# A change to a kernel

A Trainium2 kernel in raw Bass. Each change is traced through the code before it is run; then its result is given, and at the end why.

## The inputs

From the reference program:

~~~python
D_MODEL = 1024
BATCH = 1
SEQ = 256
DEPTH = 1
HEAD_DIM = 64
GRID_W = 64
NA_HEADS = 8
NA_KH_MAX = 8
NA_KW = 16
NA_QCB = NA_KW
NA_SPAN = 2 * NA_KW
SW_HEADS = 8
SW_KV_HEADS = 2
SW_WINDOW = 128
SW_BLOCK = 128
T5_BUCKETS = 32
T5_MAX_DIST = 128
FFN_HIDDEN = -(-8 * D_MODEL // (3 * 256)) * 256
A_W = NA_HEADS * HEAD_DIM
B_QW = SW_HEADS * HEAD_DIM
B_KVW = SW_KV_HEADS * HEAD_DIM
IN_WIDTHS = [A_W, A_W, A_W, B_QW, B_KVW, B_KVW, D_MODEL, D_MODEL]
IN_WIDTH = sum(IN_WIDTHS)
IN_SPLITS = list(np.cumsum(IN_WIDTHS)[:-1])
RMS_EPS = 1e-6
NEG_INF = -1e30
CHUNK = 64
MIX_WIDTH = D_MODEL
RET_WIDTH = MIX_WIDTH // 2
RWKV_WIDTH = MIX_WIDTH - RET_WIDTH
RET_HEADS = 4
RET_HEAD_DIM = RET_WIDTH // RET_HEADS
RWKV_HEAD_DIM = 64
RWKV_HEADS = RWKV_WIDTH // RWKV_HEAD_DIM
DECAY_LORA = 64
AAA_LORA = 64
GATE_LORA = 128
RWKV_COLS = 3 * RWKV_WIDTH + DECAY_LORA + AAA_LORA + GATE_LORA
IN_COLS = 4 * RET_WIDTH + RWKV_COLS
N_GROUPS = 4
EXPERTS_PER_GROUP = 8
TOP_K = 2
def setup_inputs(seed=0):
    out = dict(first_inputs(seed))
    for name, value in second_inputs(seed + 1).items():
        if name != "x":
            out[name + "_2"] = value
    return out
def setup_inputs(seed=0):
    import zlib
    import numpy as np
    out = dict(_drawn_inputs(seed))
    spreads = {}
    factors = {'q_norm_a': 3.502,
     'k_norm_a': 3.23,
     'q_norm_b': 4.144,
     'k_norm_b': 4.974,
     'sink_b': 6.514,
     't5_table': 3.097,
     'ret_gn_gain_2': 3.738,
     'rwkv_k_k_2': 3.939,
     'rwkv_gn_gain_2': 7.001,
     'norm2_gain_2': 2.877,
     'b_route_group_2': 8.0,
     'b_route_expert_2': 3.577,
     'final_norm_gain_2': 2.852}
    for name, (base, spread) in spreads.items():
        noise = np.random.default_rng([zlib.crc32(name.encode()), seed]).standard_normal(out[name].shape)
        drawn = base * np.exp(spread * noise) if base else spread * noise
        out[name] = __import__('jax').numpy.asarray(drawn.astype(out[name].dtype))
    for name, factor in factors.items():
        out[name] = (out[name] * factor).astype(out[name].dtype)
    return out
~~~

## The kernel

This version passes the check below. Parts that the changes do not touch are left out, as marked.

~~~python
from contextlib import ExitStack
import numpy as np
import concourse.bass as bass
from concourse import mybir
F32 = mybir.dt.float32
F32R = mybir.dt.float32r
I32 = mybir.dt.int32
ALU = mybir.AluOpType
ACT = mybir.ActivationFunctionType
AX = mybir.AxisListType.X
P = 128
T = 256
NT = T // P
# ... lines 14 to 16 left out
GRID_W = 64
# ... lines 18 to 21 left out
NQKV = 3 * A_W + 512 + 256
FFN = 2816
FFK = FFN // P
# ... lines 25 to 27 left out
RET_H, RET_D = 4, 128
RW_H = 8
CH = 64
NCH = T // CH
# ... lines 32 to 40 left out
SLOT = 4096
# ... lines 42 to 46 left out
    at, out = base, {}
# ... lines 48 to 56 left out
LM = layout(("M", 14 * 1024), ("fT", FTC * 257), ("RT", 2048), ("gap", 498), ("N", 4096), base=B0)
LE = layout(("G", 256), ("Gw", 256), ("GT", 256), ("sg", 512), ("h", 512), ("hT", 512), base=NQ * QUAD)
ARENA = max(L1["end"], LM["end"], LE["end"])
CHUNK = 2048
# ... lines 61 to 64 left out
W_NAT = (L1["nat"][0], L1["nat"][0] + NQKV)
W_PROB, W_PROBT, W_SPARE = (place(L1[n][0]) for n in ("prob", "probT", "spare"))
W_RING = (place(SLOT), place(SLOT + CHUNK), place(LM["M"][0] + CHUNK))
W_FFN = place(LF["end"])
# ... lines 69 to 75 stand in the diff
ROWS = layout(("sink", 8), ("brt", 36), ("ret_gn", 512), ("rw_gn", 512))
def constants():
    c = np.zeros((P, CST["end"]), np.float32)
    def put(name, a):
        lo, hi = CST[name]
        c[:, lo:hi] = np.asarray(a, np.float32).reshape(P, hi - lo)
# ... lines 82 to 92 left out
    put("mAd", (i < p) & (p // 16 == i // 16))
    put("m16T", (p < i) & (p // 32 == i // 32) & (p // 16 != i // 16))
    put("m32T", (p < i) & (p // 64 == i // 64) & (p // 32 != i // 32))
# ... lines 96 to 101 stand in the diff
    half = RET_D // 2
# ... lines 103 to 105 left out
    put("cos", tile(np.cos(ang)))
    put("sin", tile(np.sin(ang)))
# ... lines 108 to 111 left out
    first = dec[:, :P, :].transpose(1, 0, 2).reshape(P, -1)
# ... lines 113 to 125 left out
def plan_fills():
    f = []
    def add(who, *key):
        f.append((key, who))
# ... lines 130 to 161 left out
    for br in range(2):
# ... lines 163 to 185 left out
    for c in RW_ORDER:
        add("dve", "rw", c)
        if c == 6:
            add("act", "rb", 2)
        if c == 3:
            for k in ("z", "za"):
# ... lines 192 to 211 stand in the diff
    add("dve", "bonus")
# ... lines 213 to 234 left out
        for t, par in Y_AFTER.get(c, ()):
# ... lines 236 to 253 left out
RW_ORDER = (6, 2, 3, 0, 1, 4, 5)
# ... lines 255 to 258 left out
def build(nc, A, out):
# ... lines 260 to 266 left out
    last = {index[key] % 8 for key in (("rank", 0), ("rank", 1), ("count",))}
    MB = [b for b in range(8) if b not in last]
    MB += sorted(last)
    with ExitStack() as ctx:
        def sb(name, shape, dt=F32):
            return ctx.enter_context(nc.sbuf_tensor(name, shape, dt))
        def sem(name):
            return ctx.enter_context(nc.semaphore(name))
# ... lines 275 to 288 left out
        cols = sb("cols", [P, COLS["end"]])
        rows = sb("rows", [P, ROWS["end"]])
        lora = sb("lora", [P, 512])
# ... lines 292 to 298 stand in the diff
        psum = ctx.enter_context(nc.psum_tensor("psum", [P, 8, 512], F32))
        def area(lay, name, *shape, of=None):
            lo, hi = lay[name]
# ... lines 302 to 312 left out
        def con(name):
            lo, hi = CST[name]
            return cst[:, lo:hi]
        def colp(name, k=None):
            lo, hi = COLS[name]
            return cols[:, lo:hi] if k is None else cols[:, lo + k:lo + k + 1]
        def row(name):
            lo, hi = ROWS[name]
# ... lines 321 to 329 left out
        negmax, esink, sums = (st[:, 64 + 32 * n:96 + 32 * n] for n in range(3))
# ... lines 331 to 351 left out
        f_r, f_k, f_v = (fT[:, 4 * n:4 * n + 4, 1:257] for n in range(3))
# ... lines 353 to 358 stand in the diff
        rsc = (mslot(3), piece(M0 + 5 * 1024, 4, P))
# ... lines 360 to 367 left out
        AtP, frP = (f[:].rearrange("p (a k) t -> p a k t", a=2) for f in (featL, featT))
        ynat, ytmp = natl["A"], natl["B"]
        S = piece(LM["RT"][0], NCH, 4, 64)
        PC = sb("PC", [P, 4, NCH])
# ... lines 372 to 399 left out
        first_in = sem("first_in")
# ... lines 401 to 407 stand in the diff
        hT_lo = sem("hT_lo")
        filled = sem("psum_filled")
# ... lines 410 to 426 left out
        lerp_ready = sem("lerp_ready")
# ... lines 428 to 433 stand in the diff
        rw_ready = sem("rw_ready")
# ... lines 435 to 443 left out
        quad_in = [[sem(f"quad_in{n}_{k}") for k in range(4)] for n in range(NQ)]
# ... lines 445 to 449 left out
        padded = [sem(f"padded_{n}") for n in ("A", "r")]
# ... lines 451 to 469 left out
        RPB = rpb.shape[1]
        rpb_copies = nc.dram_tensor("rpb_copies", (8, GRID_W, RPB), F32, kind="Internal").ap()
# ... lines 472 to 490 left out
        for u in range(-(-FFK // 4)):
            kn = min(4, FFK - 4 * u)
# ... lines 493 to 507 left out
        for br in range(2):
# ... lines 509 to 521 left out
        def wview(name, part=0, of=None):
            n = uname[name]
# ... lines 524 to 575 stand in the diff
            if step == CHUNK // 2:
                return high[:].rearrange("p (k n) -> p k n", k=k), view, rounded
# ... lines 578 to 584 stand in the diff
        def lo_cols(g, k, lo, n):
            return chunks[g][1](ring_r)[:, k, lo:lo + n]
        def wait_chunk_read(eng, g):
            if chunk_last[g]:
                wait_filled(eng, *chunk_last[g])
            else:
# ... lines 591 to 601 stand in the diff
            eng.wait_ge(emptied[who_of[key]], turn[key] + 1)
        def bank(*key):
            return psum[:, index[key] % 8, :]
        class Steps:
            def __init__(self, eng, s):
                self.eng, self.sem, self.n, self.drains = eng, s, 0, 0
            def link(self, ins):
                ins.then_inc(self.sem, 1)
                self.n += 1
                self.eng.wait_ge(self.sem, self.n)
            def empty(self, who, ins, *key):
                assert who_of[key] == who and turn[key] == self.drains, (key, turn[key], self.drains)
                self.drains += 1
                ins.then_inc(emptied[who], 1)
                self.eng.wait_ge(emptied[who], self.drains)
# ... lines 617 to 625 left out
        def bc(ap, n):
            return ap.unsqueeze(len(ap.shape)).to_broadcast([*ap.shape, n])
        @block.sync
        def _(sp):
            for t in range(NT):
                nc.sync.dma_start(x[:, t, :], A["x"][t * P:(t + 1) * P, :]).then_inc(x_in[t], 16)
            for n, parts in enumerate(units):
# ... lines 633 to 638 left out
                if n == 0:
                    off, k, w, src = parts[0]
                    for h in range(2):
                        cols_ = slice(w // 2 * h, w // 2 * (h + 1))
                        nc.sync.dma_start(piece(off, k, w)[:, :, cols_], src[:, :, cols_]).then_inc((first_in, slot_in[0])[h], 16)
                    continue
                for off, k, w, src in parts:
                    nc.sync.dma_start(piece((n % NSLOT) * SLOT + off, k, w), src).then_inc(slot_in[n % NSLOT], 16)
# ... lines 647 to 657 left out
            def moe_stream(r, first):
                if first:
# ... lines 660 to 664 left out
                    wait_filled(sp, "wo2", 0, 1)
                    load_quad(0, 2, pieces=range(3))
                    wait_filled(sp, "wo2", 1, 0)
                    load_quad(0, 2, pieces=(3,))
                    wait_filled(sp, "wo2", 1, 1)
# ... lines 670 to 693 left out
        def _(pool):
# ... lines 695 to 701 left out
            for h in range(8):
                for half in range(2):
                    src = bass.AP(tensor=rpb_copies.tensor, offset=h * GRID_W * RPB + (5 - half) * 31 + 15,
                                  ap=[[RPB - 1, GRID_W], [31, 6], [1, GRID_W]])
                    nc.gpsimd.dma_start(biasA[64 * half:64 * half + 64, h], src).then_inc(biasA_in, 16)
            wait_emptied(pool, "t5")
            nc.gpsimd.dma_start(t5_copies, tb_sb.unsqueeze(1).to_broadcast([8, P, REL])).then_inc(t5_stored, 16)
# ... lines 709 to 717 stand in the diff
                pool.wait_ge(beside, 2 * n + 1)
# ... lines 719 to 729 left out
            wait_filled(pool, "wo2", 1, 1)
# ... lines 731 to 738 left out
            def link(ins):
                ins.then_inc(share_step, 1)
                steps[0] += 1
                pool.wait_ge(share_step, steps[0])
# ... lines 743 to 749 left out
        def _(pe):
            at = [0]
            def begin(*key):
                n = index[key]
                assert n == at[0], (key, n, at[0])
                at[0] += 1
                if n >= 8:
                    wait_emptied(pe, *fills[n - 8][0])
                return psum[:, n % 8, :]
            def end(ins):
                ins.then_inc(filled, 1)
            mm, tr = nc.tensor.matmul, nc.tensor.transpose
# ... lines 762 to 797 left out
            def project(key, name, c, first=False):
                b = begin(*key).rearrange("p (t n) -> p t n", t=NT)
                g = chunk_of[name, c]
                wait_split(pe, g)
                for t in range(NT):
                    ins = project_tile(b, g, t, first=first)
                end(ins)
# ... lines 805 to 818 left out
            def turn_qk(*names):
                for name in names:
                    s = ("qa", "ka", "qb", "kb").index(name)
                    for t in range(NT):
                        if name == "kb":
                            src = [kdup[:, t, kv, :] for kv in range(2)]
# ... lines 825 to 840 left out
            def scores(i):
                br, t, g = i // 4, i // 2 % 2, i % 2
                banks = [begin("S", i, par).rearrange("p (a k) -> p a k", a=2) for par in range(2)]
# ... lines 844 to 915 left out
            banks = {(t, n): begin("down", t, n) for n in range(2) for t in range(NT)}
# ... lines 917 to 932 left out
            def lora_up(name, lo, sem_, src):
# ... lines 934 to 940 left out
            for c in RW_ORDER:
# ... lines 942 to 944 left out
                if c == 3:
# ... lines 946 to 958 stand in the diff
                               lambda: pe.wait_ge(rot_ready, t + 1))
            for j in range(3):
                b = begin("rs", j)
                for name in ("q", "k"):
                    wait_emptied(pe, "rT", name, 1)
                if j < 2:
                    for a in range(2):
                        ins = mm(b[:, T * a:T * a + T], rkT[:, 2 * j + a, 0:P], rqT[:, 2 * j + a, :], start=True, stop=True)
                else:
# ... lines 968 to 974 stand in the diff
                for a in range(4):
                    for kt in range(t + 1):
                        lhs = rsc[0][:, a, t * P:(t + 1) * P] if kt == 0 else rsc[1][:, a, :]
# ... lines 978 to 984 stand in the diff
                    transposes(("natl", w, t), [src[w][:, k, t * P:(t + 1) * P] for k in range(4)],
                               lambda: pe.wait_ge(rw_ready, 1))
            b = begin("bonus")
# ... lines 988 to 992 left out
            def mat(name):
                lhs, rhs = sides[name]
                for t in range(NT):
                    for par in range(2):
                        b = begin("mat", name, t, par).rearrange("p (i q) -> p i q", i=4)
                        side_r = name in ("Arb", "Ark")
                        pe.wait_ge(padded[side_r], 2)
# ... lines 1000 to 1066 left out
            def outputs(t, par):
                b = begin("Y", t, par)
                for p2 in range(2):
                    wait_emptied(pe, "U", 2 * t + 1, p2)
                    wait_emptied(pe, "mat", "Ark", t, p2)
# ... lines 1072 to 1083 left out
            for c in range(NCH):
                t, ro = c // 2, 64 * (c % 2)
                tok = slice(CH * c, CH * c + CH)
                banks = [begin("U", c, par) for par in range(2)]
# ... lines 1088 to 1127 left out
                project_tile(ahead[c], chunk_of[("wo2", 0), c], 0)
# ... lines 1129 to 1134 left out
                project_tile(ahead[c], chunk_of[("wo2", 0), c], 1, range(DK // 2))
# ... lines 1136 to 1138 left out
                    end(project_tile(ahead[j], chunk_of[("wo2", 0), j], 1, range(DK // 2, DK)))
# ... lines 1140 to 1255 left out
        def _(act):
# ... lines 1257 to 1267 left out
            def root(lo, n, d, k):
                n_roots[0] += 1
                act.wait_ge(var_ready, n_roots[0])
                s = st[:, lo:lo + n]
                fn(s, s, ACT.Sqrt, scale=1.0 / d, bias=eps_col[:, k:k + 1]).then_inc(root_ready, 1)
# ... lines 1273 to 1349 left out
            first = {n: chunk_of[n, 0] for n in (("p1", 5), ("br", 0), ("wo", 0), ("ffn", 0), ("down", 0), ("rw", 3), ("p2", 0),
                                              ("wo2", 0))}
            root(*QK_SUMS[1], HD, 0)
            for i in range(9):
# ... lines 1354 to 1359 left out
                if i < 8:
# ... lines 1361 to 1375 left out
                    wait_filled(act, "p1", u, c)
# ... lines 1377 to 1398 left out
            squares(1, lambda t: wait_emptied(act, "wo", 1, 1))
# ... lines 1400 to 1402 left out
            for u in range(FFK // 2):
                high_part(first["ffn", 0] + 2 * u + 4)
                wait_emptied(act, "gate", u)
# ... lines 1406 to 1414 left out
            squares(2, lambda t: wait_emptied(act, "down", t, 1))
            high_part(first["rw", 3] + 2)
            for n, c in enumerate(RW_ORDER):
# ... lines 1418 to 1424 left out
                if c == 3:
                    for name, dst, bias in (("z", sw, "w0"), ("za", sa, "a0")):
                        for h in range(2):
                            wait_filled(act, name, h)
                            b = bank(name, h).rearrange("p (f t) -> p f t", f=2)
                            a.link(fn(dst[:, 2 * h, :], b[:, 0, :], ACT.Sigmoid, bias=colp(bias, 2 * h)))
                            empty(fn(dst[:, 2 * h + 1, :], b[:, 1, :], ACT.Sigmoid, bias=colp(bias, 2 * h + 1)), name, h)
# ... lines 1432 to 1440 stand in the diff
                    a.link(fn(Ein, Ls, ACT.Exp, scale=-DECAY))
                    fn(Eex, Le, ACT.Exp, scale=-DECAY).then_inc(decay_ready, 1)
            def ret_move(u, c):
                wait_filled(act, "p2", u, c)
                if 2 * u + c + 3 < 8:
                    high_part(first["p2", 0] + 2 * u + c + 3)
                lo = 512 * u + 256 * c
                b = bank("p2", u, c).rearrange("p (t n) -> p t n", t=NT)
                for t in range(NT):
                    ins = fn(retn[:, t, lo:lo + 256], b[:, t, :], ACT.Silu if u == 3 else ACT.Copy, scale=st[:, 4 + t:5 + t])
                    if t == 0:
                        a.link(ins)
                empty(ins, "p2", u, c)
# ... lines 1454 to 1472 stand in the diff
            for t in range(NT):
# ... lines 1474 to 1477 left out
            dst = {"P2": P2, "P4": P4, "P8T": P8T, "T16T": TT, "T32T": TT, "TT": TT, "Z1": Z, "Z2": Z}
# ... lines 1479 to 1516 left out
            squares(3, lambda t: wait_emptied(act, "wo2", 1, 1))
            for t in range(NT):
                wait_emptied(act, "logit", t)
                fn(xn[:, t, :].rearrange("p (k q) -> p k q", k=DK), x[:, t, :].rearrange("p (q k) -> p k q", k=DK), ACT.Copy,
                   scale=st[:, 6 + t:7 + t]).then_inc(xn_ready, 1)
# ... lines 1522 to 1548 left out
        def _(dve):
# ... lines 1550 to 1552 left out
            tt, ts, stt = nc.vector.tensor_tensor, nc.vector.tensor_scalar, nc.vector.scalar_tensor_tensor
            red = nc.vector.tensor_reduce
            roots = [0]
            def root(ins, ap, meanwhile=None):
                ins.then_inc(var_ready, 1)
                roots[0] += 1
                if meanwhile:
                    meanwhile()
                dve.wait_ge(root_ready, roots[0])
                link(nc.vector.reciprocal(ap, ap))
# ... lines 1563 to 1567 left out
            def norm():
                for t in range(NT):
                    ts(xn[:, t, :], x[:, t, :], inverse(0, t), None, ALU.mult).then_inc(xn_ready, 1)
# ... lines 1571 to 1581 left out
            def resid_low(n, j):
                highs[0] += 1
                dve.wait_ge(feat_hi, highs[0])
                v_, high, low = (ffn_v, *ffn_parts) if n == 1 else (featL, featR, featLR)
# ... lines 1586 to 1591 stand in the diff
                for t, h in places:
                    wait_filled(dve, "nt", 0, t, h)
                    gain = bc(colp("norm0")[:, 4 * h:4 * h + 4], P)
# ... lines 1595 to 1601 stand in the diff
                    tt(view(featLR, t, h), view(featL, t, h), view(featR, t, h).bitcast(F32), ALU.subtract).then_inc(feat_lo, 1)
# ... lines 1603 to 1608 left out
            for k, e in enumerate((EPS, 1e-5, 64e-5)):
                nc.vector.memset(eps_col[:, k:k + 1], e).then_inc(eps_ready, 1)
            dve.wait_ge(ident_in, 32)
# ... lines 1612 to 1618 stand in the diff
                sums_of = []
                for u, lo, H in units_:
                    wait_emptied(dve, "p1", u, 0 if u == 4 else 1)
# ... lines 1622 to 1625 left out
                    sums_of.append(s)
                    ins = red(s, tmp[:, :, 0:64 * H].rearrange("p t (h d) -> p t h d", h=H), AX, ALU.add)
# ... lines 1628 to 1634 stand in the diff
                    for t in range(NT):
                        s = s_both[:, t]
                        q3 = nat[:, t, lo:lo + 64 * H].rearrange("p (h d) -> p h d", h=H)
                        if u == 4:
                            dst = kdup[:, t].rearrange("p v (c d) -> p v c d", c=2)
                            tt(dst, q3.unsqueeze(2).to_broadcast([P, 2, 2, 64]), bc(bc(s, 2), 64), ALU.mult)                                .then_inc(qk_ready, 1)
# ... lines 1641 to 1653 stand in the diff
                    wait_filled(dve, "S", i, par)
# ... lines 1655 to 1670 left out
                    ts(m, m, -1.0, None, ALU.mult).then_inc(max_ready, 1)
            def weighted(i):
# ... lines 1673 to 1683 left out
                link(nc.vector.reciprocal(s, s))
                wait_filled(dve, "PV", i)
# ... lines 1686 to 1703 stand in the diff
                        dve.wait_ge(gates_ready, br + 1)
                        g = sig[:, t, 1024 * br + 512 * n:1024 * br + 512 * n + 512]
                        empty(tt(g, g, bank("br", br, n, t), ALU.mult), "br", br, n, t)
# ... lines 1707 to 1745 stand in the diff
                    xs = x[:, t, 512 * n:512 * n + 512]
                    empty(tt(xs, xs, bank("down", t, n), ALU.add), "down", t, n)
            for j in range(4):
# ... lines 1749 to 1758 stand in the diff
            def lerp(c0, n, diff=dtmp):
                cur = fT[:, c0:c0 + n, 1:257]
                link(tt(diff[:, 0:n, :], fT[:, c0:c0 + n, 0:256], cur, ALU.subtract))
                for c in range(n):
                    link(stt(fT[:, c0 + c, 1:257], diff[:, c, :], colp("mu", c0 + c), fT[:, c0 + c, 1:257],
# ... lines 1764 to 1807 stand in the diff
                wait_emptied(dve, "p2", 1, 1)
# ... lines 1809 to 1811 left out
                cos = con("cos")[:, 64 * t:64 * t + 64].unsqueeze(1).to_broadcast([P, 8, 64])
                sin = con("sin")[:, 64 * t:64 * t + 64].unsqueeze(1).to_broadcast([P, 8, 64])
                link(tt(w4[:, 0], x1, cos, ALU.mult))
                link(tt(w4[:, 1], x2, sin, ALU.mult))
                link(tt(w4[:, 2], x1, sin, ALU.mult))
# ... lines 1817 to 1822 stand in the diff
                lo = CST["dec"][0] + 512 * j
                empty(tt(dst, bank("rs", j), cst[:, lo:lo + 512], ALU.mult), "rs", j)
            def head_norm(y, work, H, src, emptied_key, after_mean=None, at_root=None):
# ... lines 1826 to 1837 left out
                    link(ins)
# ... lines 1839 to 1854 stand in the diff
                tt(y, y, retn[:, t, 1536:2048], ALU.mult).then_inc(mixed_ready, 1)
# ... lines 1856 to 1881 left out
            dst = {"P2T": P2T, "P4T": P4T}
            extra = {"Aak": (AakT, "mlt"), "Arb": (ArbT, "mle"), "Ark": (ArkT, "mle")}
            for name, who in INVERSE:
                if who == "dve":
                    for t in range(NT):
                        for par in range(2):
# ... lines 1888 to 1893 left out
                            else:
                                dve.wait_ge(x0_ready, 2 * t + par + 1)
# ... lines 1896 to 1902 stand in the diff
                r = slice(64 * (c % 2), 64 * (c % 2) + 64)
# ... lines 1904 to 1924 left out
            for t in range(NT):
# ... lines 1926 to 1928 left out
                head_norm(y, w, RW_H, y, None, *((first_lows, lambda: low_moved("mT", 1, 0)) if t else ()))
# ... lines 1930 to 1936 stand in the diff
                empty(tt(xs, xs, bank("wo2", n // 2, n % 2).rearrange("p (t n) -> p t n", t=NT), ALU.add), "wo2", n // 2, n % 2)
# ... lines 1938 to 1944 stand in the diff
# ... lines 1945 to 1963 left out
            first_max(one2, m2, lambda: tt(by_group(oh1), one1[:, :, 1:5], bc(chosen, 8), ALU.mult).then_inc(oh1_ready, 1))
# ... lines 1965 to 1975 left out
            nc.vector.reciprocal(w1, w1).then_inc(share_ready, 1)
# ... lines 1977 to 2015 left out
            with dve.If(most > CAP):
                with dve.Fori(1, ROUNDS) as r:
                    with dve.If(most > r * CAP):
                        ts(rank, rank, -float(CAP), None, ALU.add).then_inc(shifted, 1)
# ... lines 2020 to 2030 left out
            for t in range(NT):
                dve.wait_ge(rms_ready, NT * 4 + t + 1)
                s = st[:, 8 + t:9 + t]
                nc.vector.reciprocal(s, s).then_inc(factor_ready, 1)
# ... lines 2035 to 2039 left out
def kernel(**inputs):
# ... lines 2041 to 2044 left out
    two = lambda a: np.concatenate([a[0], a[0]])[:, None]
# ... lines 2046 to 2068 left out
    A = {k: nc.dram_tensor(f"in_{k}", a.shape, F32, kind="ExternalInput").ap() for k, a in arrays.items()}
# ... lines 2070 to 2073 left out
~~~

## The check

Each version is built for the chip and then run in the instruction-level simulator with its race detector on. The run must end, and the outputs must be finite and agree with the reference within bounds. A version can fail by a data race, a semaphore race, a deadlock, NaN or inf, wrong values, a read of memory that it has not written, or a refusal by the build. The simulator fills memory that was never written with NaN and refuses most reads of bytes that still belong to an earlier tile. The race detector takes semaphore waits and drains, with what follows from them, as order. Queue order serves between TensorE's matmuls and transposes, except in the row-tile case below; on another engine it does not order a compute instruction's write after an earlier compute instruction's read, whatever the distance. It also counts as data races, when nothing orders them, two engines on one PSUM bank and 32-partition quadrant, reads included; two matmuls from different row tiles of one tiling mode into one bank and quadrant; and two Pool instructions in which different Q7 cores both read or both write the same 16 partitions, the cores being counted from each operand's start partition. A wait on an engine's compute instruction covers its earlier compute instructions. Most reads of SBUF or PSUM bytes last written under another tensor's name are refused, padding included.

## Change 1, to the kernel above

~~~diff
--- before.py
+++ after.py
@@ -69,7 +69,7 @@
 assert LM["N"] == (W_PROBT[0], W_SPARE[0] + CHUNK) and L1["prob"][0] >= LF["end"] + 3 * CHUNK
 CST = layout(("ident", 128), ("reset", T), ("winm", 64), ("wina", 64), ("slot", CAP), ("desc", 8),
              ("mAdT", 128), ("mAd", 128), ("m16T", 128), ("m32T", 128), ("mlt", 128), ("mle", 128),
-             ("same", 128), ("sel", 2), ("before", 128), ("ones", 128), ("cos", 128), ("sin", 128),
+             ("same", 128), ("pick", 128), ("sel", 2), ("before", 128), ("ones", 128), ("cos", 128), ("sin", 128),
              ("dec", 1536))
 COLS = layout(("norm0", 8), ("norm1", 8), ("norm2", 8), ("norm3", 8), ("qa", 1), ("ka", 1), ("qb", 1), ("kb", 1),
               ("mu", FTC), ("w0", 4), ("a0", 4), ("k_k", 4), ("k_a", 4), ("r_k", 4))
@@ -96,6 +96,7 @@
     put("mlt", (p < i) & (p // 64 == i // 64))
     put("mle", (p <= i) & (p // 64 == i // 64))
     put("same", p // 64 == i // 64)
+    put("pick", (p % 16 == 0) & (p // 16 % 2 == i // 64))
     put("sel", p // 64 == np.arange(2)[None, :])
     put("before", p < i)
     put("ones", np.ones((P, P)))
@@ -192,20 +193,22 @@
                 for b in range(2):
                     add("act", k, b)
         if c == 0:
+            add("act", "ss")
+        if c == 4:
             for b in range(2):
-                add("act", "ss", b)
+                add("dve", "kn", b)
     for u in range(3):
         for c in range(2):
             add("act", "p2", u, c)
+    add("act", "p2", 3, 0)
     for s in ("q", "k"):
         for t in range(NT):
             add("act", "rT", s, t)
     for j in range(3):
         add("dve", "rs", j)
-    add("act", "p2", 3, 0)
+    add("act", "p2", 3, 1)
     for t in range(NT):
         add("dve", "ro", t)
-    add("act", "p2", 3, 1)
     for w in ("A", "B", "K", "V"):
         for t in range(NT):
             add("act", "natl", w, t)
@@ -292,7 +295,7 @@
         gup = sb("gup", [P, 512])
         wr = sb("wr", [P, DK, 36])
         t5b = sb("t5b", [33, 8])
-        st = sb("st", [P, 512])
+        st = sb("st", [P, 256])
         rt = sb("rt", [P, 1024])
         cnt = sb("cnt", [P, 2], I32)
         gain3 = sb("gain3", [P, DK])
@@ -353,6 +356,7 @@
         At, Bt = (piece(LM["RT"][0] + 1024 * n, 4, T) for n in range(2))
         natl = {w: piece(LM["N"][0] + 1024 * n, NT, 512) for n, w in enumerate("ABKV")}
         dtmp, kk, kk2, sw, sa, Ls, Le = (mslot(n) for n in range(7))
+        knorm = kk2[:, 0, :]
         Einv, Ein, Eex, kp, rk, BhT, KhT = sw, Ls, Le, kk2, dtmp, sa, kk2
         retn = piece(M0 + 7 * 1024, NT, 2048)
         rqT, rkT = (piece(M0 + n * 1024, 4, T) for n in (11, 6))
@@ -401,7 +405,7 @@
         slot_in = [sem(f"slot_in{n}") for n in range(NSLOT)]
         down_read = sem("down_read")
         hi_ready = sem("hi_ready")
-        lo_ready = {w: sem(f"lo_ready_{w}") for w in ("dve", "pool")}
+        lo_ready = sem("lo_ready")
         feat_hi = sem("feat_hi")
         feat_lo = sem("feat_lo")
         hT_hi = sem("hT_hi")
@@ -428,6 +432,8 @@
         lora_act = sem("lora_act")
         kk_ready = sem("kk_ready")
         kk2_ready = sem("kk2_ready")
+        kn_ready = sem("kn_ready")
+        kn_first = sem("kn_first")
         scan_ready = sem("scan_ready")
         decay_ready = sem("decay_ready")
         rot_ready = sem("rot_ready")
@@ -524,52 +530,48 @@
             off, k, w, _ = units[n][part]
             return piece((n % NSLOT) * SLOT + off, k, w, of=of)
         chunks, chunk_of, chunk_last = [], {}, []
-        def chunk(name, c, view, hi, last, by):
+        def chunk(name, c, view, hi, last):
             chunk_of[name, c] = len(chunks)
-            chunks.append((name, view, hi, by))
+            chunks.append((name, view, hi))
             chunk_last.append(last)
         def cols256(name, c):
             return lambda of: wview(name, 0, of)[:, :, 256 * c:256 * c + 256]
         ring = (*W_SIG, W_QK, W_SPARE)
         for n in range(9):
             u, c = n // 2, n % 2
-            chunk(("p1", u), c, cols256(("p1", u), c), ring[n % 4], ("p1", u, c), "dve")
+            chunk(("p1", u), c, cols256(("p1", u), c), ring[n % 4], ("p1", u, c))
         for n in range(8):
             u, c = 5 + n // 2, n % 2
-            chunk(("p1", u), c, cols256(("p1", u), c), (W_SPARE, W_NAT)[n % 2], ("p1", u, c), "pool" if n > 1 else "dve")
+            chunk(("p1", u), c, cols256(("p1", u), c), (W_SPARE, W_NAT)[n % 2], ("p1", u, c))
         ring = (W_SPARE, W_NAT, W_QK, W_PROB)
         for br in range(2):
             for c in range(2):
                 chunk(("br", br), c, lambda of, br=br, c=c: wview(("br", br), 0, of)[:, :, 512 * c:512 * c + 512], ring[2 * br + c],
-                      ("br", br, c, 1), "pool")
+                      ("br", br, c, 1))
         ring = (W_SPARE, W_NAT, W_FFN, W_PROB)
         for n in range(4):
-            chunk(("wo", n // 2), n % 2, cols256(("wo", n // 2), n % 2), ring[n], ("wo", n // 2, n % 2), "pool")
+            chunk(("wo", n // 2), n % 2, cols256(("wo", n // 2), n % 2), ring[n], ("wo", n // 2, n % 2))
         ring = (W_FFN, W_PROBT, W_PROB, W_SPARE)
         for n in range(FFK):
             u, c = n // 2, n % 2
-            chunk(("ffn", u), c, lambda of, u=u, c=c: wview(("ffn", u), c, of), ring[n % 4], (("gate", "up")[c], u),
-                  "pool" if n < 4 else "dve")
+            chunk(("ffn", u), c, lambda of, u=u, c=c: wview(("ffn", u), c, of), ring[n % 4], (("gate", "up")[c], u))
         for n in range(FFK // 2):
             chunk(("down", n // 2), n % 2, lambda of, n=n: wview(("down", n // 2), 0, of)[:, 2 * (n % 2):2 * (n % 2) + 2, :],
                   ring[(FFK + n) % 4],
-                  ("down", 1, 1) if n == FFK // 2 - 1 else None, "dve")
+                  ("down", 1, 1) if n == FFK // 2 - 1 else None)
         ring = (W_PROBT, W_SPARE, W_FFN)
         for n, c in enumerate(RW_ORDER):
-            chunk(("rw", c // 2), c % 2, cols256(("rw", c // 2), c % 2), ring[n % 3], ("rw", c), "dve" if n < 2 else "pool")
+            chunk(("rw", c // 2), c % 2, cols256(("rw", c // 2), c % 2), ring[n % 3], ("rw", c))
         for n in range(8):
-            chunk(("p2", n // 2), n % 2, cols256(("p2", n // 2), n % 2), ring[(n + len(RW_ORDER)) % 3], ("p2", n // 2, n % 2),
-                  "pool")
+            chunk(("p2", n // 2), n % 2, cols256(("p2", n // 2), n % 2), ring[(n + len(RW_ORDER)) % 3], ("p2", n // 2, n % 2))
         for n in range(4):
-            chunk(("wo2", n // 2), n % 2, cols256(("wo2", n // 2), n % 2), W_RING[n % 3], ("wo2", n // 2, n % 2), "dve")
-        before, lo_level, taken, made = [], [], {}, {"dve": 0, "pool": 0}
-        for g, (_, _, hi, by) in enumerate(chunks):
+            chunk(("wo2", n // 2), n % 2, cols256(("wo2", n // 2), n % 2), W_RING[n % 3], ("wo2", n // 2, n % 2))
+        before, taken = [], {}
+        for g, (_, _, hi) in enumerate(chunks):
             before.append(taken.get(hi))
             taken[hi] = g
-            made[by] += 1
-            lo_level.append(made[by])
         def hi_view(g):
-            _, view, hi, _ = chunks[g]
+            _, view, hi = chunks[g]
             view, rounded, high = view(arena), view(ring_r), hi_r[hi]
             k, n = view.shape[1], view.shape[2]
             step = hi[1] - hi[0]
@@ -578,7 +580,7 @@
             high = high[:].rearrange("p (a r) -> p a r", a=2)[:, :, 0:CHUNK // 2].rearrange("p a (k n) -> p a k n", n=n)
             return [high] + [w.rearrange("p (a k) n -> p a k n", a=2) for w in (view, rounded)]
         def hi_cols(g, k, lo, n):
-            _, view, hi, _ = chunks[g]
+            _, view, hi = chunks[g]
             at_ = k * view(arena).shape[2] + lo
             at_ = hi[at_ // (CHUNK // 2)] - hi[0] + at_ % (CHUNK // 2)
             return hi_r[hi][:, at_:at_ + n]
@@ -591,11 +593,7 @@
                 name, c = next(key for key, n in chunk_of.items() if n == g)
                 eng.wait_ge(down_read, 2 * name[1] + c + 1)
         def wait_split(eng, g):
-            eng.wait_ge(lo_ready[chunks[g][3]], lo_level[g])
-        def low_part(eng, tensor_tensor, g):
-            eng.wait_ge(hi_ready, g + 1)
-            high, view, low = hi_view(g)
-            tensor_tensor(low, view, high.bitcast(F32), ALU.subtract).then_inc(lo_ready[chunks[g][3]], 1)
+            eng.wait_ge(lo_ready, g + 1)
         def wait_filled(eng, *key):
             eng.wait_ge(filled, index[key] + 1)
         def wait_emptied(eng, *key):
@@ -709,9 +707,6 @@
             pool.wait_ge(t5_stored, 16)
             src = bass.AP(tensor=t5_copies.tensor, offset=P - 1, ap=[[REL - 1, P], [P * REL, 8], [1, EXT]])
             nc.gpsimd.dma_start(biasB, src).then_inc(biasB_in, 16)
-            for g, c in enumerate(chunks):
-                if c[3] == "pool":
-                    low_part(pool, nc.gpsimd.tensor_tensor, g)
             wait_filled(pool, "p2", 3, 1)
             for n, f in enumerate((AtP, frP)):
                 nc.gpsimd.memset(f[64:128, 0], 0.0).then_inc(beside, 1)
@@ -946,13 +941,29 @@
                     lora_up("z", 0, lora_act, tanh_w[:])
                     lora_up("za", 64, lerp_ready, fT[64:128, 12, 1:257])
                 if c == 0:
-                    for h in range(2):
-                        b = begin("ss", h)
-                        pe.wait_ge(kk2_ready, 1)
-                        end(mm(b, con("same"), kk2[:, 2 * h:2 * h + 2, :].rearrange("p a b -> p (a b)"), start=True, stop=True))
+                    b = begin("ss")
+                    pe.wait_ge(kk2_ready, 1)
+                    for f in range(4):
+                        ins = mm(b[32 * f:32 * f + 32, 0:T], con("same")[:, 0:P:4], kk2[:, f, :], start=True, stop=True,
+                                 skip_group_check=True)
+                    end(ins)
+                if c == 4:
+                    banks = [begin("kn", h).rearrange("p (f t) -> p f t", f=2) for h in range(2)]
+                    pe.wait_ge(kn_ready, 1)
+                    for f in range(2):
+                        if f:
+                            pe.wait_ge(kn_first, 2)
+                        for h in range(2):
+                            r = slice(32 * (2 * h + f), 32 * (2 * h + f) + 32)
+                            ins = mm(banks[h][:, f, :], con("pick")[r], knorm[r], start=True, stop=True)
+                            if f:
+                                end(ins)
+                            else:
+                                ins.then_inc(kn_first, 1)
             for u in range(3):
                 for c in range(2):
                     project(("p2", u, c), ("p2", u), c)
+            project(("p2", 3, 0), ("p2", 3), 0)
             for s, name in enumerate(("q", "k")):
                 for t in range(NT):
                     transposes(("rT", name, t), [retn[:, t, 512 * s + P * k:512 * s + P * (k + 1)] for k in range(4)],
@@ -968,7 +979,7 @@
                     for a in range(4):
                         ins = mm(b[:, P * a:P * a + P], rkT[:, a, P:T], rqT[:, a, P:T], start=True, stop=True)
                 end(ins)
-            project(("p2", 3, 0), ("p2", 3), 0)
+            project(("p2", 3, 1), ("p2", 3), 1)
             for t in range(NT):
                 b = begin("ro", t)
                 wait_emptied(pe, "rs", 2 * t if t else 1)
@@ -978,7 +989,6 @@
                         ins = mm(b[:, P * a:P * a + P], lhs, retn[:, kt, 1024 + P * a:1024 + P * (a + 1)],
                                  start=kt == 0, stop=kt == t)
                 end(ins)
-            project(("p2", 3, 1), ("p2", 3), 1)
             src = {"A": At, "B": BhT, "K": KhT, "V": f_v}
             for w in "ABKV":
                 for t in range(NT):
@@ -1432,9 +1442,8 @@
                     act.wait_ge(kk_ready, 1)
                     fn(kk2, kk, ACT.Square).then_inc(kk2_ready, 1)
                 if c == 0:
-                    for h in range(2):
-                        wait_filled(act, "ss", h)
-                        empty(fn(kk2[:, 2 * h:2 * h + 2, :].rearrange("p a b -> p (a b)"), bank("ss", h), ACT.Sqrt), "ss", h)
+                    wait_filled(act, "ss")
+                    empty(fn(knorm, bank("ss")[:, 0:T], ACT.Sqrt), "ss")
                 if c == 1:
                     act.wait_ge(scan_ready, 1)
                     a.link(fn(Einv, Ls, ACT.Exp, scale=DECAY))
@@ -1454,19 +1463,19 @@
             for u in range(3):
                 for c in range(2):
                     ret_move(u, c)
+            ret_move(3, 0)
             for name, dst in (("q", rqT), ("k", rkT)):
                 for t in range(NT):
                     wait_filled(act, "rT", name, t)
                     empty(fn(dst[:, :, t * P:(t + 1) * P], bank("rT", name, t).rearrange("p (k q) -> p k q", k=4), ACT.Copy),
                           "rT", name, t)
-            ret_move(3, 0)
-            for t in range(NT):
-                root(48, RET_H, RET_D, 1)
             ret_move(3, 1)
             for w in "ABKV":
                 for t in range(NT):
                     wait_filled(act, "natl", w, t)
                     empty(fn(natl[w][:, t, :], bank("natl", w, t), ACT.Copy), "natl", w, t)
+                if w in "BV":
+                    root(48, RET_H, RET_D, 1)
             for par in range(2):
                 r = slice(64 * par, 64 * par + 64)
                 fn(frP[r, par], f_r[r], ACT.Copy).then_inc(padded[1], 1)
@@ -1586,6 +1595,10 @@
                 cols_ = slice(2 * j, 2 * j + 2)
                 tt(low[:, cols_, :], v_[:, cols_, :], high[:, cols_, :].bitcast(F32), ALU.subtract).then_inc(feat_lo, 1)
             highs = [0]
+            def low_part(g):
+                dve.wait_ge(hi_ready, g + 1)
+                high, view, low = hi_view(g)
+                tt(low, view, high.bitcast(F32), ALU.subtract).then_inc(lo_ready, 1)
             def norm_T(*weights):
                 places = [(t, h) for t in range(NT) for h in range(2)]
                 view = lambda f, t, h: f[:, 4 * h:4 * h + 4, t * P:(t + 1) * P]
@@ -1595,7 +1608,7 @@
                     empty(tt(view(featL, t, h), bank("nt", 0, t, h).rearrange("p (k q) -> p k q", k=4), gain, ALU.mult),
                           "nt", 0, t, h)
                 for g in weights:
-                    low_part(dve, tt, g)
+                    low_part(g)
                 for t, h in places:
                     highs[0] += 1
                     dve.wait_ge(feat_hi, highs[0])
@@ -1612,7 +1625,7 @@
             norm()
             norm_T(0)
             for g in range(1, 6):
-                low_part(dve, tt, g)
+                low_part(g)
             tmp = area(L1, "prob", 4, 512)[:, 0:2, :]
             for units_, (s_lo, s_n), lows in zip((((0, 0, 8), (1, 512, 8)), ((3, 1536, 8), (4, 2048, 2))), QK_SUMS, ((6, 7), ())):
                 at = s_lo
@@ -1628,7 +1641,7 @@
                     if at < s_lo + s_n:
                         link(ins)
                         for g in lows:
-                            low_part(dve, tt, g)
+                            low_part(g)
                 root(ins, st[:, s_lo:s_lo + s_n])
                 for u, lo, H in units_:
                     s_both = sums_of.pop(0)
@@ -1641,13 +1654,13 @@
                         else:
                             tt(q3, q3, bc(s, 64), ALU.mult).then_inc(qk_ready, 1)
                 if lows:
-                    low_part(dve, tt, 8)
+                    low_part(8)
                     dve.wait_ge(params_in, PARAMS_IN)
                     dve.wait_ge(biasA_in, 16 * 16)
                     flat = biasA.rearrange("p h j k -> p (h j) k")
                     link(tt(flat, flat, con("winm").unsqueeze(1).to_broadcast([P, 48, 64]), ALU.mult))
                     link(tt(flat, flat, con("wina").unsqueeze(1).to_broadcast([P, 48, 64]), ALU.add))
-            low_part(dve, tt, chunk_of[("p1", 5), 0])
+            low_part(chunk_of[("p1", 5), 0])
             def softmax_in(i):
                 br, t, g = i // 4, i // 2 % 2, i % 2
                 for par in range(2):
@@ -1686,18 +1699,20 @@
                 dst = xn[:, t, 512 * br + 256 * g:512 * br + 256 * g + 256].rearrange("p (a b d) -> p a b d", a=2, b=2)
                 empty(tt(dst, bank("PV", i)[:, 0:256].rearrange("p (a b d) -> p a b d", a=2, b=2),
                          bc(s.rearrange("p (b a) -> p a b", b=2), 64), ALU.mult), "PV", i)
+            first = {n: chunk_of[n, 0] for n in (("p1", 5), ("br", 0), ("wo", 0), ("ffn", 0), ("down", 0), ("rw", 3), ("p2", 0))}
             for i in range(9):
                 if i == 4:
                     dve.wait_ge(biasB_in, 16)
                 if i < 8:
                     softmax_in(i)
-                if i == 0:
-                    low_part(dve, tt, chunk_of[("p1", 5), 1])
+                    low_part(first["p1", 5] + i + 1)
                 if i >= 1:
                     weighted(i - 1)
+            low_part(first["br", 0] + 1)
             for br in range(2):
                 if br == 1:
                     low_moved("oT", 1, 1)
+                    low_part(first["br", 0] + 3)
                 for n in range(2):
                     for t in range(NT):
                         wait_filled(dve, "br", br, n, t)
@@ -1707,39 +1722,49 @@
                         if br:
                             ya = sig[:, t, 512 * n:512 * n + 512]
                             tt(ya, ya, g, ALU.add).then_inc(y_ready, 1)
+                    if br:
+                        low_part(first["wo", 0] + n)
+                    elif n == 0:
+                        low_part(first["br", 0] + 2)
             for h in range(2):
                 for t in range(NT):
                     low_moved("yT", t, h)
-            first = {n: chunk_of[n, 0] for n in (("ffn", 0), ("down", 0), ("rw", 3))}
+            low_part(first["wo", 0] + 2)
             for n in range(4):
                 wait_filled(dve, "wo", n // 2, n % 2)
                 xs = x[:, :, 256 * n:256 * n + 256]
                 empty(tt(xs, xs, bank("wo", n // 2, n % 2).rearrange("p (t n) -> p t n", t=NT), ALU.add), "wo", n // 2, n % 2)
+                if n == 0:
+                    low_part(first["wo", 0] + 3)
                 if n >= 2:
                     resid_low(1, n - 2)
                 if n:
                     resid_gain(1, n - 1)
+                if n >= 2:
+                    low_part(first["ffn", 0] + n - 2)
             resid_gain(1, 3)
             for j in range(2, 4):
                 resid_low(1, j)
             diagonals(1)
+            for n in range(2, 4):
+                low_part(first["ffn", 0] + n)
             rows2 = inv_rows.unsqueeze(1).to_broadcast([P, 2, T])
             wait_emptied(dve, "rb", 1)
             for u in range(FFK // 2):
                 wait_filled(dve, "gate", u)
                 empty(tt(silu_t[:, u % 2, :].rearrange("p (f t) -> p f t", f=2), bank("gate", u).rearrange("p (f t) -> p f t", f=2),
                          rows2, ALU.mult), "gate", u)
-                low_part(dve, tt, first["ffn", 0] + 2 * u + 4)
+                low_part(first["ffn", 0] + 2 * u + 4)
                 wait_filled(dve, "up", u)
                 dve.wait_ge(silu_done, u + 1)
                 h = hTl[:, 2 * u:2 * u + 2, :]
                 empty(tt(h.rearrange("p f t -> p (f t)"), silu_t[:, u % 2, :], bank("up", u), ALU.mult), "up", u)
                 tt(h, h, rows2, ALU.mult).then_inc(h_scaled, 1)
-                low_part(dve, tt, first["ffn", 0] + 2 * u + 5)
+                low_part(first["ffn", 0] + 2 * u + 5)
                 dve.wait_ge(hT_hi, u + 1)
                 tt(hT_parts[1][:, 2 * u:2 * u + 2, :], h, hT_parts[0][:, 2 * u:2 * u + 2, :].bitcast(F32), ALU.subtract).then_inc(hT_lo, 1)
             for g in range(first["down", 0] + 4, first["rw", 3] + 1):
-                low_part(dve, tt, g)
+                low_part(g)
             for n in range(2):
                 for t in range(NT):
                     wait_filled(dve, "down", t, n)
@@ -1749,10 +1774,9 @@
                 resid_gain(2, j)
             for j in range(4):
                 resid_low(2, j)
-            low_part(dve, tt, first["rw", 3] + 1)
+            low_part(first["rw", 3] + 1)
             link(nc.vector.memset(fT[:, :, 0:1], 0.0))
             diagonals(2)
-            wait_emptied(dve, "rb", 2)
             def rw_move(c):
                 wait_filled(dve, "rw", c)
                 empty(tt(fT[:, 2 * c:2 * c + 2, 1:257], bank("rw", c).rearrange("p (f t) -> p f t", f=2), rows2, ALU.mult), "rw", c)
@@ -1764,44 +1788,57 @@
                              ALU.mult, ALU.add))
             def percol(name):
                 return bc(colp(name), T)
+            low_part(first["rw", 3] + 2)
+            wait_emptied(dve, "rb", 2)
             rw_move(6)
             lerp(12, 2)
             dve.sem_inc(lerp_ready, 1)
+            low_part(first["rw", 3] + 3)
             rw_move(2)
+            low_part(first["rw", 3] + 4)
             rw_move(3)
             lerp(4, 4)
             tt(kk, f_k, percol("k_k"), ALU.mult).then_inc(kk_ready, 1)
+            low_part(first["rw", 3] + 5)
             wait_emptied(dve, "z", 1)
             for c in range(4):
                 link(nc.vector.tensor_tensor_scan(Ls[:, c, :], con("reset"), sw[:, c, :], 0.0, ALU.mult, ALU.add))
             tt(Le, Ls, sw, ALU.subtract).then_inc(scan_ready, 1)
             rw_move(0)
+            low_part(first["rw", 3] + 6)
+            wait_emptied(dve, "ss")
+            link(ts(knorm, knorm, 1e-12, None, ALU.max))
+            nc.vector.reciprocal(knorm, knorm).then_inc(kn_ready, 1)
             wait_emptied(dve, "za", 1)
             for c in range(4):
                 link(ts(dtmp[:, c, :], sa[:, c, :], 1.0, colp("k_a", c), ALU.subtract, ALU.mult))
-            wait_emptied(dve, "ss", 1)
-            link(ts(kk2, kk2, 1e-12, None, ALU.max))
-            link(nc.vector.reciprocal(kk2, kk2))
-            link(tt(kk, kk, kk2, ALU.mult))
+            rw_move(1)
+            low_part(first["p2", 0])
+            rw_move(4)
+            for h in range(2):
+                wait_filled(dve, "kn", h)
+                ks = kk[:, 2 * h:2 * h + 2, :]
+                empty(tt(ks, ks, bank("kn", h).rearrange("p (f t) -> p f t", f=2), ALU.mult), "kn", h)
             link(stt(kp, dtmp, 1.0, f_k, ALU.add, ALU.mult))
             link(tt(sa, kk, sa, ALU.mult))
-            rw_move(1)
+            low_part(first["p2", 0] + 1)
+            rw_move(5)
             lerp(0, 4)
-            link(tt(rk, f_r, kp, ALU.mult))
-            link(tt(rk, rk, percol("r_k"), ALU.mult))
+            for c in range(4):
+                link(stt(rk[:, c, :], f_r[:, c, :], colp("r_k", c), kp[:, c, :], ALU.mult, ALU.mult))
+            low_part(first["p2", 0] + 2)
             dve.wait_ge(decay_ready, 1)
             link(nc.vector.tensor_copy(PC[:], Ein.rearrange("p f (c s) -> p f c s", c=NCH)[:, :, :, CH - 1]))
             link(stt(At, kk, -1.0, Eex, ALU.mult, ALU.mult))
+            low_part(first["p2", 0] + 3)
             link(tt(Bt, sa, Einv, ALU.mult))
             link(tt(f_k, kp, Einv, ALU.mult))
             link(tt(f_r, f_r, Ein, ALU.mult))
+            low_part(first["p2", 0] + 4)
             for dst, src in ((BhT, Bt), (KhT, f_k)):
-                for c in range(4):
-                    ins = tt(dst[:, c, :].rearrange("p (c s) -> p c s", c=NCH), src[:, c, :].rearrange("p (c s) -> p c s", c=NCH),
-                             bc(PC[:, c, :], CH), ALU.mult)
-                    link(ins)
-            rw_move(4)
-            rw_move(5)
+                by_chunk = lambda ap: ap.rearrange("p f (c s) -> p f c s", c=NCH)
+                link(tt(by_chunk(dst), by_chunk(src), bc(PC[:], CH), ALU.mult))
+            low_part(first["p2", 0] + 5)
             lerp(8, 4, kk)
             dve.sem_inc(rw_ready, 1)
             for t in range(NT):
@@ -1817,6 +1854,7 @@
                 link(tt(w4[:, 3], x2, cos, ALU.mult))
                 link(tt(x1, w4[:, 0], w4[:, 1], ALU.subtract))
                 tt(x2, w4[:, 2], w4[:, 3], ALU.add).then_inc(rot_ready, 1)
+                low_part(first["p2", 0] + 6 + t)
             for j in range(3):
                 wait_filled(dve, "rs", j)
                 dst = (rsc[0][:, 2 * j:2 * j + 2, :] if j < 2 else rsc[1]).rearrange("p a b -> p (a b)")
@@ -1839,16 +1877,16 @@
                 link(tt(work, y, y, ALU.mult))
                 root(red(q, per(work), AX, ALU.add), q, at_root)
                 link(tt(per(y), per(y), bc(q, d), ALU.mult))
+            wait_filled(dve, "p2", 3, 1)
+            for par in range(2):
+                r = slice(64 * par, 64 * par + 64)
+                nc.vector.tensor_copy(AtP[r, par], At[r]).then_inc(padded[0], 1)
             dve.wait_ge(rot_ready, NT)
             for t in range(NT):
                 wait_filled(dve, "ro", t)
                 y = xn[:, t, 0:512]
                 head_norm(y, xn[:, t, 512:1024], RET_H, bank("ro", t), ("ro", t))
                 link(tt(y, y, row("ret_gn"), ALU.mult))
-            wait_filled(dve, "p2", 3, 1)
-            for par in range(2):
-                r = slice(64 * par, 64 * par + 64)
-                nc.vector.tensor_copy(AtP[r, par], At[r]).then_inc(padded[0], 1)
             wait_emptied(dve, "p2", 3, 1)
             for t in range(NT):
                 y = xn[:, t, 0:512]
@@ -1896,7 +1934,7 @@
                                 empty(tt(flat(X), flat(X), bank(*key), ALU.add), *key)
                 if name == "X2":
                     for n in range(2):
-                        low_part(dve, tt, chunk_of[("wo2", 0), n])
+                        low_part(chunk_of[("wo2", 0), n])
                 for e in INV_EXTRA.get(name, ()):
                     mat(e, extra[e])
             for c in range(NCH):
@@ -1930,7 +1968,7 @@
                 link(tt(y, y, gnat[:, t, :], ALU.mult))
                 tt(xn[:, t, 512:1024], y, bonus_v[:, t, :], ALU.add).then_inc(mixed_ready, 1)
             low_moved("mT", 1, 1)
-            low_part(dve, tt, chunk_of[("wo2", 1), 0])
+            low_part(chunk_of[("wo2", 1), 0])
             for n in range(4):
                 wait_filled(dve, "wo2", n // 2, n % 2)
                 xs = x[:, :, 256 * n:256 * n + 256]
@@ -1938,7 +1976,7 @@
                 if n:
                     resid_gain(3, n - 1)
                 if n == 0:
-                    low_part(dve, tt, chunk_of[("wo2", 1), 1])
+                    low_part(chunk_of[("wo2", 1), 1])
             resid_gain(3, 3)
             flat5 = lambda m: m.rearrange("p t g e -> p (t g) e")
             link(nc.vector.memset(lg[:, :, 0, 0:4], NEG))
~~~

### Trace

1. Hunks in order.
- CST gains ("pick", 128), with a `put`.
- `plan_fills`: "ss" becomes one fill; "kn" 0/1 (dve) follow rw 4; p2 3 0 moves before rT, and p2 3 1 before ro.
- `st` goes from 512 to 256 columns; `knorm = kk2[:, 0, :]`.
- `lo_ready` becomes one semaphore; `kn_ready` and `kn_first` are new; `chunk` loses `by`; Pool's low-part loop is removed.
- PE: ss becomes four column tiles, kn becomes four 32-row matmuls, and the projections are reordered.
- ACT: one ss sqrt; the ret roots move to after natl B and V.
- DVE: all low parts, kn scaling, fused rk, 4-D PC multiply, earlier AtP copies, earlier rw_move(4)/(5).

2. Does DVE make low parts in exact chunk order? `wait_split` waits `lo_ready >= g+1`, so order is essential. Numbers: p1 0..16, br 17..20, wo 21..24, ffn 25..46, down 47..57, rw 58..64, p2 65..72, wo2 73..76.
- Start: 0, 1..5, 6 and 7, 8, 9. The loop `first["p1", 5] + i + 1` gives 10..17. Then br+1 = 18, after n == 0 comes 19, br == 1 gives 20, n = 0, 1 give 21, 22.
- Then 23, 24, then n = 2, 3 give 25, 26, then 27, 28. The u loop gives 29, 30 at u=0, 39, 40 at u=5, 49, 50 at u=10. The range 51..58 follows.
- Then 59, 60, 61, 62, 63, 64, then 65..70, and the rotation gives 71, 72. wo2 gives 73, 74, 75, 76.
No gap or repeat, so one counter with a single writer is sound.

3. Do PE fills match the plan? The plan gives rw 0, ss, rw 1, rw 4, kn 0, kn 1, rw 5. PE projects rw c, then runs the `c == 0` or `c == 4` block: identical. Then p2 00..21, 30, rT q0 q1 k0 k1, rs 0..2, p2 31, ro 0, 1, natl; PE agrees. DVE drains rw 1, rw 4, kn 0, kn 1, rw 5. ACT drains ss, seven p2, rT, p2 31, natl. The `assert turn[key]` is met.

4. Bank waits (n-8): kn 0 and kn 1 wait for z 0 and z 1, rw 5 for za 0, p2 00 for za 1, p2 10 for ss, p2 21 and 30 for kn 0 and 1, ro 0 and 1 for rT q0 and q1. All are drained without needing the waiting fill.

5. ss values. lhsT is `con("same")[:, 0:P:4]`, 128×32, and output row 32f+m sums head 0 of block f for m<16 (4m<64), head 1 otherwise. All 128 rows are written. Outputs start at 0/32/64/96, legal column tiles; the Trainium skill's PSUM page says different quadrants have separate zero regions, so four starts do not disturb each other. ACT waits for filled ss, after all four reads of kk2, before writing knorm over kk2 block 0. That ordering holds.

6. kn values. `pick` is 1 where p%16==0 and (p//16)%2 == i//64. For rows 32q..32q+31 the only ones are at 32q for i<64 and 32q+16 for i≥64: head 0 and head 1 of block q=2h+f. Bank h, columns f, matches `kk[:, 2h:2h+2]`. knorm is at most 1e12, so 0·knorm stays zero. Operands both start at row 32q.

7. Row tiles: bank kn 0 gets row tile 0 then 32, bank kn 1 gets 64 then 96. Is queue order the only thing between them? For f=1, `pe.wait_ge(kn_first, 2)` precedes both, and both f=0 matmuls increment it. The pair with the same f uses different banks. The second start clears bits only, and the f=0 result is complete. `end` fires for h=0 then h=1, agreeing with the indices.

8. knorm hazards. DVE waits emptied ss, links the max, and reciprocal increments `kn_ready`, on which PE waits. kp (also kk2) is written only after filled kn 1, which covers every PE read. `empty` waits between the kk writes and `tt(sa, kk, sa)`. dtmp gets the k_a factor, is read by the linked kp, and only then is reused by lerp(0,4) and rk.

9. Values after that: stt rk = (f_r·r_k)·kp, as before. rw_move(0) and (1) precede lerp(0,4), and 4, 5 precede lerp(8,4,kk); kk's last reader, At, is linked. `bc(PC[:], CH)` is [P,4,NCH,CH]; three free dims appear already in the kdup multiply. KhT overwrites kp after f_k has read it.

10. Blocking between DVE low parts and ACT highs, p2 side: 68 needs ret_move(0,0), hence p2 00, whose low 65 is done. 69 needs p2 01 and 70 needs p2 10. 71 needs ret_move(1,1), already required by `wait_emptied(dve, "p2", 1, 1)`; 72 needs ret_move(2,0), low 69. No cycle. The rw highs are left out; ring predecessors of 61..67 are rw 6, 2, 3, 0, 1, 4, 5, and each low follows its fill's availability, so nothing printed closes a circle.

11. Attention and wo side: low 25 sits before DVE drains wo 1 1, while ACT's `squares(1, ...)` waits for that drain. If ACT made high 25 after squares, it would hang. Lines 1377 to 1398 and 1400 to 1402 are left out, so this cannot be decided. Its slot's prior chunk 23 (wo 1 0) is filled by then, so the early place is possible.

12. Roots: DVE ro 0 waits for a root that ACT runs after natl B. natl A0..B1 need banks from rT k0, k1, rs 0, rs 1, all drained. The second root follows V1, whose bank needs ro 1. The emptying lines inside head_norm are left out; it passes `("ro", t)` in, and the source must be consumed before squaring y, hence before that root. With this the chain advances.

13. AtP lies in featL. The copies wait for filled p2 3 1, the last projection from it, and Pool's memsets keep their wait on the same fill. At is complete. natl writes W_PROBT and W_SPARE only after natl fills, later on PE than p2 3 1, which itself waited for DVE's low 72. No overlap is unordered.

14. Space falls: +128 words of cst, -256 of st. Printed st columns reach 160. Left-out uses above 255 cannot be seen. `pick` comes in with cst, and the only printed loads wait is DVE's `params_in`, long before kn_ready. Removing Pool's loop drops only subtracts, and every printed reader now waits on the single semaphore.

15. Weighing: no printed fault was met. The riskiest new access is the second row tile's write into each kn bank, closed by `pe.wait_ge(kn_first, 2)`. What remains is the unseen ACT order of high parts around squares(1). The forecast is that the version passes.

Verdict before the run: it passes the check (chance of passing: 80 in 100).

### Result

The version passed the check. It also gave the right result on a Trainium2 chip.

## Why change 1 passed

A near version failed with a data race:

~~~text
PsumBankConflict: PSUM bank conflict (core 0): PE WRITE(psum) and the earlier PE WRITE(psum) both use PSUM bank 1, partitions 0-31, and nothing orders them: the earlier instruction is PE instruction #3060 and engine PE is only synchronized with PE instructions through #2963. PSUM collision: two Tensor Engine matmuls from different row tiles (stationary operands at SBUF partitions 0 and 32, tiling mode 32x128) write the same PSUM bank quadrant (partitions 0-127 and 0-127) without ordering. The PE array runs different row tiles of one tiling mode concurrently; on trn2 this is NRT error 1004 (PSUM_COLLISION) at 4 or more fp32 columns per matmul and silently wrong sums at 1-2 columns.
[cut]
~~~

From that version to this one:

~~~diff
--- before.py
+++ after.py
@@ -434,4 +434,5 @@
         kk2_ready = sem("kk2_ready")
         kn_ready = sem("kn_ready")
+        kn_first = sem("kn_first")
         scan_ready = sem("scan_ready")
         decay_ready = sem("decay_ready")
@@ -948,11 +949,16 @@
                     end(ins)
                 if c == 4:
-                    for h in range(2):
-                        b = begin("kn", h).rearrange("p (f t) -> p f t", f=2)
-                        pe.wait_ge(kn_ready, 1)
-                        for f in range(2):
+                    banks = [begin("kn", h).rearrange("p (f t) -> p f t", f=2) for h in range(2)]
+                    pe.wait_ge(kn_ready, 1)
+                    for f in range(2):
+                        if f:
+                            pe.wait_ge(kn_first, 2)
+                        for h in range(2):
                             r = slice(32 * (2 * h + f), 32 * (2 * h + f) + 32)
-                            ins = mm(b[:, f, :], con("pick")[r], knorm[r], start=True, stop=True)
-                        end(ins)
+                            ins = mm(banks[h][:, f, :], con("pick")[r], knorm[r], start=True, stop=True)
+                            if f:
+                                end(ins)
+                            else:
+                                ins.then_inc(kn_first, 1)
             for u in range(3):
                 for c in range(2):
~~~

The riskiest place is the pair of matmuls that fill one "kn" bank. In bank h the slice `r` starts at partition 64h for f=0 and 64h+32 for f=1. The two therefore use different row tiles of one tiling mode, yet both write partitions 0-127 of the same bank. The different column halves `banks[h][:, f, :]` do not separate them.

The rule comes from the task's check, the message and the PSUM page: such writes need an order that queue order does not give. `pe.wait_ge(kn_first, 2)` supplies it. Both f=0 matmuls carry `ins.then_inc(kn_first, 1)`, so both are complete before either f=1 matmul starts. Matmuls of equal f write different banks and may overlap.

The near version issued f=0 and f=1 back to back with no wait. Its message names stationary operands "at SBUF partitions 0 and 32", tiling mode 32x128, one bank. That is likely the h=0 pair, f=0 then f=1; the message prints no fill key. It says PE was synchronized with itself only through #2963, before the earlier instruction #3060. The lines that differ add the semaphore, its increments and the wait. They also begin both banks first and put `f` outside `h`. Of these, only the wait orders the two row tiles of one bank.

The passing version was also right on a Trainium2 chip. The near version was not run there; the message and the PSUM page both give error 1004 at 4 or more columns, and these matmuls write 256 each.

The trace in hindsight. The forecast was right. Step 7 decided it: it asks whether queue order alone separates the row tiles and closes on `kn_first`.

Step 14 is false twice. "the only printed loads wait is DVE's `params_in`": `dve.wait_ge(ident_in, 32)`, `biasA_in` and `biasB_in` are printed too. "drops only subtracts": the removed `low_part` also waited with `eng.wait_ge(hi_ready, g + 1)` and incremented `lo_ready`.

Steps 10, 11, 12 and 14 leaned on left-out lines: ACT's high parts, the body of `head_norm`, unseen `st` uses and the load of `cst`. The pass settles those doubts for this build, including the place of high 25 around `squares(1, ...)`.

To carry over. When a change splits the contraction over 32-row slices of the operands, list for each PSUM bank and 32-partition quadrant the row tiles of one tiling mode that write it, and require a wait or an explicit drain between two different ones, even when their columns are disjoint.
